# A 256-token trunk of gated convolution, MLPs and state-space layer

A Trainium2 kernel in Tile, and a series of changes to it. Each change is traced through the code, then its result is given.

`run_steps` walks a list of weight steps; each step's fp32 `raw` tile (3 slots) is fetched on the sync queue and split by half into `hi` and `lo` tiles (4 slots each), which TensorE multiplies into PSUM accumulators. ScalarE rounds `hi`, and VectorE or GpSimd subtracts to form `lo`. At the step `self.barrier` the hook `begin` runs the first blocks of the state-space layer: `ssm_front` projects and transposes chunks, `ssm_scan` runs the recurrence on VectorE, and `ssm_back` adds the state's share and applies Gelu. Tables `W`, `M`, `R` and `V` come over the same sync queue as the weights, and `fetch` puts each transfer behind `self.fetched`. Data dependencies are tracked, a slot frees when all accesses to its tile are done, and `behind` adds issue-order edges on one engine.

## The inputs

The reference program's inputs, by name, type and shape:

~~~text
x: float32 [1, 256, 2048]
mix_norm: float32 [2, 2048]
conv_w_in: float32 [1, 2048, 4096]
conv_b_in: float32 [1, 4096]
conv_dw: float32 [1, 31, 2048]
conv_dw_b: float32 [1, 2048]
conv_ln_g: float32 [1, 2048]
conv_ln_b: float32 [1, 2048]
conv_w_out: float32 [1, 2048, 2048]
conv_b_out: float32 [1, 2048]
ssm_lambda_re: float32 [1, 128, 64]
ssm_lambda_im: float32 [1, 128, 64]
ssm_log_dt: float32 [1, 128]
ssm_b_re: float32 [1, 128, 64, 16]
ssm_b_im: float32 [1, 128, 64, 16]
ssm_c_re: float32 [1, 128, 16, 64]
ssm_c_im: float32 [1, 128, 16, 64]
ssm_d: float32 [1, 2048]
ssm_w_glu: float32 [1, 2048, 4096]
mlp_norm: float32 [2, 2048]
mlp_w_up: float32 [2, 2048, 8192]
mlp_w_down: float32 [2, 8192, 2048]
final_norm: float32 [2048]
~~~

## The kernel

This version passes the check below. Parts that the changes do not touch are left out, as marked.

~~~python
from contextlib import ExitStack, nullcontext
import math
import concourse.bass as bass
import concourse.tile as tile
from concourse import mybir
from concourse.masks import make_identity
from concourse._compat import with_exitstack
F32 = mybir.dt.float32
F32R = mybir.dt.float32r
AF = mybir.ActivationFunctionType
ALU = mybir.AluOpType
AX = mybir.AxisListType.X
PSUM = bass.MemoryType.PSUM
DRAM = bass.MemoryType.DRAM
P = 128
EPS = 1e-6
D = 2048
T = 256
KB = D // P
NB = T // P
NS = D // 512
TAPS = 31
PAD = TAPS - 1
G, ST, GC = 128, 64, 16
CH = 8
VW = PAD + T + 2
NQ = 4
EARLY = 4
PACKED = (12, 13, 14, 15)
URGENT = 300
class Trunk:
    def __init__(self, ctx, tc, a, out):
# ... lines 33 to 35 left out
        pool = lambda name, bufs, **k: ctx.enter_context(tc.tile_pool(name=name, bufs=bufs, **k))
# ... lines 37 to 52 left out
    def blk_tile(self, shape, dt=F32, name="blk"):
        return self.blk.tile(shape, dt, tag="blk", name=name)
    def t4(self, shape, name="t4"):
        return self.tmp.tile(shape, F32, tag="t4", name=name)
    def t2(self, shape, name="t2"):
        return self.tmp.tile(shape, F32, tag="t2", name=name, bufs=3)
    def bank(self, shape, name="bank"):
        return self.ms.tile(shape, F32, tag="ms", name=name)
    def acc2(self, name="acc"):
        return self.acc.tile([P, 2, 512], F32, tag="acc", name=name)
    def add(self, view, shape, consume, pre=None):
        self.steps.append((view, shape, consume, pre))
    def add_f(self, w2d, k0, c0, consume, pre=None):
        self.add(w2d[k0 * P:(k0 + 8) * P, c0:c0 + 256].rearrange("(k p) n -> p k n", p=P), [P, 8, 256], consume, pre)
    def add_t(self, w2d, k0, c0, consume, pre=None):
        self.add(w2d[k0 * P:(k0 + 4) * P, c0:c0 + 512].rearrange("(k p) n -> p k n", p=P), [P, 4, 512], consume, pre)
    def fetch(self, out, in_):
        with self.behind(self.fetched) if self.fetched is not None else nullcontext():
            self.fetched = self.nc.sync.dma_start(out=out, in_=in_)
    def load(self, i, half=None):
        view, shape, _, _ = self.steps[i]
        if not half:
            self.raws[i] = self.w.tile(shape, F32, tag="raw", name="raw", bufs=3)
        raw = self.raws[i]
        nk = shape[1] // 2
        k = slice(0, shape[1]) if half is None else slice(half * nk, half * nk + nk)
        if len(shape) == 4:
            for j in range(shape[2]):
                self.fetch(raw[:, k, j, :], view[:, k, j, :])
        else:
            self.fetch(raw[:, k], view[:, k])
        self.loaded = i + 1
    def split(self, h, urgent=True):
        i, half = divmod(h, 2)
        raw = self.raws[i] if half == 0 else self.raws.pop(i)
        nk = raw.shape[1] // 2
        sl = raw[:, half * nk:(half + 1) * nk]
        hi = self.w.tile([P, nk] + list(raw.shape[2:]), F32R, tag="hi", name="hi", bufs=4)
        lo = self.w.tile([P, nk] + list(raw.shape[2:]), F32R, tag="lo", name="lo", bufs=4)
        with self.tc.high_priority(offset=URGENT if urgent else 0):
            self.nc.scalar.activation(hi, sl, AF.Copy)
            eng = self.nc.gpsimd if i in self.pool_lo else self.nc.vector
            ins = eng.tensor_tensor(out=lo, in0=sl, in1=hi.bitcast(F32), op=ALU.subtract)
            if i in self.pool_lo:
                self.pool_ins = ins
        self.parts[h] = (hi, lo)
    def after(self, n, fn):
        self.pending.append([n, fn])
    def tick(self):
        for e in self.pending:
            e[0] -= 1
        due = [e for e in self.pending if e[0] <= 0]
        self.pending = [e for e in self.pending if e[0] > 0]
        for e in due:
            e[1]()
    def pop_bg(self, budget):
        self.credit += budget
        while self.credit > 0 and self.bg:
            c, fn = self.bg.pop(0)
            fn()
            self.credit -= c
        if not self.bg:
            self.credit = 0
    def flush(self):
        self.pop_bg(1e9)
        self.credit = 0
    def run_steps(self):
        n = 2 * len(self.steps)
        ns = 0
        for h in range(n):
            i, half = divmod(h, 2)
            while self.loaded < min(len(self.steps), i + 4):
                self.load(self.loaded)
            _, _, consume, pre = self.steps[i]
            if i == self.barrier and half == 0:
                pre()
                self.barrier = pre = None
                with self.behind(self.sq), self.behind(self.fronts):
                    while ns < h + 4:
                        self.split(ns, False)
                        ns += 1
            while ns < min(n, h + 4, n if self.barrier is None else 2 * self.barrier):
                self.split(ns)
                ns += 1
            if half == 0 and pre is not None:
                pre()
            hi, lo = self.parts.pop(h)
            consume(hi, lo, half)
            self.tick()
            self.pop_bg(self.rate)
        while self.pending:
            self.tick()
    def keep_warm(self, n, after):
        ps = self.bank([P, P], name="warm")
        with self.behind(after):
            for _ in range(n):
                self.nc.tensor.matmul(ps, lhsT=self.ident, rhs=self.ident, start=True, stop=True)
    def mm_f(self, accs, xT, hi, lo, k0, first, last):
        mm = self.nc.tensor.matmul
        for kk in range(4):
            x = xT(k0 + kk)
            for m in range(2):
                c = slice(m * P, (m + 1) * P)
                mm(accs[m], lhsT=hi[:, kk, c], rhs=x, start=first and kk == 0, stop=False)
                mm(accs[m][:, 0:T], lhsT=lo[:, kk, c], rhs=x[:, 0, :], start=False, stop=last and kk == 3)
    def mm_g(self, accs, xT, hi, lo, k0, first, last):
        mm = self.nc.tensor.matmul
        for kk in range(4):
            x = xT(k0 + kk)
            for m in range(2):
                c = slice(m * P, (m + 1) * P)
                mm(accs[m], lhsT=hi[:, kk, c], rhs=x[:, 0, :], start=first and kk == 0, stop=False)
                mm(accs[m], lhsT=hi[:, kk, c], rhs=x[:, 1, :], start=False, stop=False)
                mm(accs[m], lhsT=lo[:, kk, c], rhs=x[:, 0, :], start=False, stop=last and kk == 3)
    def mm_t(self, acc, act, hi, lo, first, last):
        mm = self.nc.tensor.matmul
        for kk in range(2):
            ak = act(kk)
            for b in range(NB):
                t = slice(b * P, (b + 1) * P)
                mm(acc[:, b, :], lhsT=ak[:, 0, t], rhs=hi[:, kk, :], start=first and kk == 0, stop=False)
                mm(acc[:, b, :], lhsT=ak[:, 0, t], rhs=lo[:, kk, :], start=False, stop=False)
                self.mm_last = mm(acc[:, b, :], lhsT=ak[:, 1, t], rhs=hi[:, kk, :], start=False, stop=last and kk == 1)
    def hsplit(self, raw, hi, lo):
        self.nc.scalar.activation(hi, raw, AF.Copy)
        self.nc.vector.tensor_tensor(out=lo, in0=raw, in1=hi.bitcast(F32), op=ALU.subtract)
    def new_hT(self):
        self.hT2 = [self.blk_tile([P, 8, 2, T], F32R, name="hT") for _ in range(2)]
    def hT(self, k):
        return self.hT2[k // 8][:, k % 8]
    def to_features(self, src, g, k0, n):
        nc = self.nc
        for k in range(k0, k0 + n, 2):
            ps = self.bank([P, 2, T], name="xt")
            for kk in range(2):
                for b in range(NB):
                    nc.tensor.transpose(ps[:, kk, b * P:(b + 1) * P], src[:, b, (k + kk) * P:(k + kk + 1) * P], self.ident)
            for kk in range(2):
                gk = g[:, k + kk:k + kk + 1]
                h = self.hT(k + kk)
                nc.scalar.activation(h[:, 0, :], ps[:, kk, :], AF.Copy, scale=gk)
                nc.vector.scalar_tensor_tensor(out=h[:, 1, :], in0=ps[:, kk, :], scalar=gk,
                                               in1=h[:, 0, :].bitcast(F32), op0=ALU.mult, op1=ALU.subtract)
    def sumsq(self, ssq, n, both=False):
        for b in range(NB):
            junk = self.t2([P, 512], name="junk")
            x, acc = self.x[:, b, n * 512:(n + 1) * 512], ssq[:, b, n:n + 1]
            if both and b == 1:
                self.nc.vector.scalar_tensor_tensor(out=junk, in0=x, scalar=1.0, in1=x, op0=ALU.mult, op1=ALU.mult,
                                                    accum_out=acc)
            else:
                self.sq = self.nc.scalar.activation(junk, x, AF.Square, accum_out=acc)
    def new_ssq(self):
        return self.small.tile([P, NB, NS], F32, tag="ssq", name="ssq")
    def rstd_tok(self, ssq):
        ss = self.small.tile([P, NB], F32, tag="ss", name="ss")
        self.nc.vector.tensor_reduce(out=ss, in_=ssq, axis=AX, op=ALU.add)
        return self.pow_rstd(ss, 1.0 / D)
    def pow_rstd(self, ss, scale):
        nc = self.nc
        m = self.small.tile([P, NB], F32, tag="ssm", name="ssm")
        nc.vector.tensor_scalar(out=m, in0=ss, scalar1=scale, scalar2=EPS, op0=ALU.mult, op1=ALU.add)
        r = self.small.tile([P, NB], F32, tag="rstd", name="rstd")
        self.pow_ins = nc.gpsimd.tensor_tensor(out=r, in0=m, in1=self.mhalf, op=ALU.pow)
        return r
    def bcast_tok(self, col, copy=True):
        nc = self.nc
        dg = self.small.tile([P, T], F32, tag="dg", name="dg")
        self.dg = nc.vector.tensor_scalar(out=dg[:, 0:P], in0=self.ident, scalar1=col[:, 0:1], scalar2=None, op0=ALU.mult)
        nc.scalar.activation(dg[:, P:T], self.ident, AF.Copy, scale=col[:, 1:2])
        ps = self.bank([P, 1, T], name="bc")
        nc.tensor.matmul(ps[:, 0, :], lhsT=self.ones, rhs=dg, start=True, stop=True)
        if not copy:
            return ps
        sb = self.small.tile([P, 1, T], F32, tag="bcs", name="bcs", bufs=1)
        nc.vector.tensor_copy(out=sb, in_=ps)
        return sb
    def setup(self):
        nc, a, const = self.nc, self.a, self.const
        m0 = self.small.tile([KB, P], F32, tag="dg", name="m0")
        nc.scalar.dma_start(out=m0, in_=a["mix_norm"][0].rearrange("(k p) -> k p", p=P))
        self.x = const.tile([P, NB, D], F32, name="x")
# ... lines 235 to 239 left out
        self.ident = const.tile([P, P], F32, name="ident")
        make_identity(nc, self.ident)
        self.ones = const.tile([P, P], F32, name="ones")
        nc.vector.memset(self.ones, 1.0)
        self.mhalf = const.tile([P, NB], F32, name="mhalf")
        nc.vector.memset(self.mhalf, -0.5)
        self.mix0 = const.tile([P, KB], F32, name="mix0")
# ... lines 247 to 270 left out
        self.vecs = const.tile([P, P], F32, name="vecs")
        nc.vector.tensor_copy(out=self.vecs[:, 0:r], in_=ps[:, 0:r])
        self.dw = const.tile([P, KB, 32], F32, name="dw")
# ... lines 274 to 278 left out
        self.m32 = const.tile([P, 32], F32, name="m32")
        nc.vector.tensor_reduce(out=self.m32, in_=self.ident.rearrange("p (q c) -> p c q", c=32), axis=AX, op=ALU.add)
        self.q4 = const.tile([P, P], F32, name="q4")
# ... lines 282 to 288 left out
    def packed_taps(self):
# ... lines 290 to 293 left out
        def prep():
            dp = self.t2([P, n, 4, 8], name="dp")
            for r in range(4):
                for g in range(4):
                    nc.vector.tensor_copy(out=dp[32 * r:32 * r + 32, :, g, :],
                                          in_=self.dw[32 * g:32 * g + 32, PACKED[0]:, r::4])
            for i in range(n):
                self.after(1 + 8 * i, lambda i=i: block(dp[:, i], i))
        def block(dp, i):
            with self.behind(self.pool_ins):
                nc.gpsimd.tensor_tensor(
                    out=self.wpk[:, i], in0=dp.rearrange("p g q -> p (g q)").unsqueeze(2).broadcast_to([P, 32, 32]),
                    in1=self.m32.unsqueeze(1).broadcast_to([P, 32, 32]), op=ALU.mult)
        self.after(16, prep)
    def behind(self, ins):
        return self.tc.issue_after(getattr(ins, "ins", ins))
    def vec(self, name):
        r, n = self.vcol[name]
        return self.vecs[:, r:r + n]
    def conv_in(self):
# ... lines 314 to 318 left out
        for c in range(KB):
            for kc in range(2):
                def consume(hi, lo, half, c=c, kc=kc):
                    if kc == 0 and half == 0:
                        st["acc"] = self.acc2()
                    A = st["acc"][:, :, 0:T]
                    hi, lo = (t.rearrange("p k h c -> p k (h c)") for t in (hi, lo))
                    self.mm_g([A[:, 0], A[:, 1]], self.hT, hi, lo, kc * 8 + half * 4,
                              kc == 0 and half == 0, kc == 1 and half == 1)
                    if kc == 1 and half == 1:
                        self.gate(c, A)
# ... lines 330 to 332 left out
    def vb(self, c):
        return self.vT2[c // 8][:, c % 8, :]
    def cblk(self, c):
        return self.vb(c)[:, PAD:PAD + T]
    def cblks(self, c, n):
        return self.vT2[c // 8][:, c % 8:c % 8 + n, PAD:PAD + T]
    def gate(self, c, A):
        nc = self.nc
        b_in = self.vec("b_in")
        t = self.tmp.tile([P, 2, T], F32, tag="ga", name="ga", bufs=2)
# ... lines 343 to 351 left out
    def depthwise_packed(self, c):
        nc = self.nc
        i = PACKED.index(c)
        R = self.R[:, i % 3]
        last = c == KB - 1
        if last:
# ... lines 358 to 365 left out
            warm = self.small.tile([P, 1], F32, tag="ld", name="ld")
            self.warm = nc.scalar.activation(warm, R[:, 0, 0:1], AF.Silu)
        else:
            vd = self.dram.tile([P, VW], F32, name=f"vd{i}")
            nc.scalar.dma_start(out=vd, in_=self.vb(c))
            def fetch():
                for r in range(4):
                    nc.scalar.dma_start(out=R[32 * r:32 * r + 32],
                                        in_=vd.rearrange("(g c) t -> c g t", g=4)[:, :, r:r + T + 28])
            self.after(1, fetch)
        def products(ps, q0, q1):
            for q in range(q0, q1):
                for g in range(4):
                    nc.tensor.matmul(ps[32 * g:32 * g + 32, :], lhsT=self.wpk[:, i, 8 * g + q, :],
                                     rhs=R[:, g, 4 * q:4 * q + T], start=q == 0, stop=q == 7, skip_group_check=True)
        def finish(ps):
            dwb = self.vec("dw_b")[:, c:c + 1]
            if last:
                self.stt(self.cblk(c), ps, dwb, self.shift, ALU.add, ALU.subtract)
            else:
                nc.scalar.activation(self.cblk(c), ps, AF.Identity, bias=dwb)
        def run(q=8):
            ps = self.acc2(f"pk{c}")[:, 0, 0:T] if i % 2 else self.bank([P, T], name=f"pk{c}")
            products(ps, 0, q)
            if q < 8:
                self.ln_feed(c - 1)
                products(ps, q, 8)
            finish(ps)
            if c < KB - 2:
                self.ln_feed(c)
# ... lines 396 to 426 left out
    def colsum(self, out, cs, src, first):
        mm = self.nc.tensor.matmul
        for i, c in enumerate(cs):
            q = c % 4
            mm(out[32 * q:32 * q + 32], lhsT=self.ones[:, 0:32], rhs=src(i), start=first and c < 4, stop=True,
               skip_group_check=True)
# ... lines 433 to 447 left out
    def ln_shift(self):
# ... lines 449 to 453 left out
        self.shift = self.const.tile([P, T], F32, name="shift")
# ... lines 455 to 457 left out
    def centre(self, c, n):
        nc = self.nc
        v = self.cblks(c, n)
        nc.vector.tensor_tensor(out=v, in0=v, in1=self.shift.unsqueeze(1).broadcast_to([P, n, T]), op=ALU.subtract)
        sq = self.t4([P, n, T], name="sq")
        nc.scalar.activation(sq, v, AF.Square)
        cs = range(c, c + n)
        self.colsum(self.stat[:, 0, :], cs, lambda i: self.cblk(cs[i]), True)
        self.colsum(self.stat[:, 1, :], cs, lambda i: sq[:, i, :], False)
# ... lines 467 to 479 left out
    def ln_finish(self):
# ... lines 481 to 494 left out
        s2 = self.small.tile([P, NB], F32, tag="ld2", name="ld2")
        nc.scalar.activation(s2, lst[:, 0, :], AF.Square)
        var = self.small.tile([P, NB], F32, tag="lv", name="lv")
        self.stt(var, lst[:, 1, :], float(D), s2, ALU.mult, ALU.subtract)
        rt = self.small.tile([P, NB], F32, tag="rstd", name="rstd")
# ... lines 500 to 503 left out
        def centred(k):
            self.stt(self.cblks(k, 2), self.cblks(k, 2), float(D), tot.unsqueeze(1).broadcast_to([P, 2, T]),
                     ALU.mult, ALU.subtract)
# ... lines 507 to 525 left out
    def conv_out(self):
        w = self.a["conv_w_out"][0]
        st = {}
        def pre():
            self.flush()
            self.ln_finish()
            self.rate = 2.5
            bo = self.blk_tile([P, D], name="bo")
            self.nc.gpsimd.dma_start(out=bo, in_=self.a["conv_b_out"].broadcast_to([P, D]))
            for n in range(NS):
                s = slice(n * 512, (n + 1) * 512)
                self.nc.gpsimd.tensor_tensor(out=self.x[:, :, s], in0=self.x[:, :, s],
                                             in1=bo[:, s].unsqueeze(1).broadcast_to([P, NB, 512]), op=ALU.add)
            self.ssm_prep()
        for n in range(NS):
            for kc in range(4):
                def consume(hi, lo, half, n=n, kc=kc):
                    if half == 0 and kc == 0:
                        st["acc"] = self.acc2()
# ... lines 545 to 557 left out
                self.add_t(w, kc * 4, n * 512, consume, pre if n == 0 and kc == 0 else None)
    def add_x(self, acc, n, apart=False):
        s = self.x[:, :, n * 512:(n + 1) * 512]
        for b in (slice(0, 1), slice(1, 2)) if apart else (slice(0, 2),):
            self.nc.vector.tensor_tensor(out=s[:, b], in0=s[:, b], in1=acc[:, b], op=ALU.add)
    def feed(self, n, ssq, g):
        self.sumsq(ssq, n)
        self.after(2, lambda: self.to_features(self.x, self.vec(g), 4 * n, 4))
        if n == NS - 1:
            def fin():
                self.rstdB = self.bcast_tok(self.rstd_tok(ssq))
            self.after(4, fin)
    def mlp(self, layer, last_slice, hooks=None):
        w_up, w_dn = self.a["mlp_w_up"][layer], self.a["mlp_w_down"][layer]
        nsl = self.DF // 1024
        rT = {}
        def up(s):
            for q in range(4):
                for kc in range(2):
                    def consume(hi, lo, half, q=q, kc=kc):
                        if kc == 0 and half == 0:
                            if q == 0:
                                rT[s] = self.blk_tile([P, 8, 2, T], F32R, name="rT")
                            rT["acc"] = self.acc2()
                        A = rT["acc"]
                        self.mm_f([A[:, 0], A[:, 1]], self.hT, hi, lo, kc * 8 + half * 4,
                                  kc == 0 and half == 0, kc == 1 and half == 1)
                        if kc == 1 and half == 1:
                            if s == 0 and q == 1 and layer == 0:
                                self.rate = 2.5
                            if s == 0 and q == 0:
                                self.after(1, lambda: self.relu2(A, rT[s], 2 * q))
                            else:
                                self.relu2(A, rT[s], 2 * q)
                    self.add_f(w_up, kc * 8, s * 1024 + q * 256, consume)
        def down(s):
            for n in range(NS):
                for kc in range(2):
                    def consume(hi, lo, half, n=n, kc=kc):
                        if kc == 0 and half == 0:
                            rT["acc"] = self.acc2()
                        k0 = kc * 4 + half * 2
                        self.mm_t(rT["acc"], lambda kk: rT[s][:, k0 + kk], hi, lo,
                                  kc == 0 and half == 0, kc == 1 and half == 1)
                        if kc == 1 and half == 1:
                            self.add_x(rT["acc"], n, s == nsl - 1 and n == NS - 1)
                            if s == nsl - 1:
                                last_slice(n)
                    self.add_t(w_dn, s * 8 + kc * 4, n * 512, consume, (hooks or {}).get((nsl - 1 - s, n, kc)))
        up(0)
        for s in range(1, nsl):
            up(s)
            down(s - 1)
        down(nsl - 1)
# ... lines 612 to 622 left out
    def tt(self, out, a, b, op):
        self.nc.vector.tensor_tensor(out=out, in0=a, in1=b, op=op)
    def ts(self, out, a, s1, op0, s2=None, op1=None):
        if s2 is None:
            self.nc.vector.tensor_scalar(out=out, in0=a, scalar1=s1, scalar2=None, op0=op0)
        else:
            self.nc.vector.tensor_scalar(out=out, in0=a, scalar1=s1, scalar2=s2, op0=op0, op1=op1)
    def stt(self, out, a, s, b, op0, op1):
        return self.nc.vector.scalar_tensor_tensor(out=out, in0=a, scalar=s, in1=b, op0=op0, op1=op1)
# ... lines 632 to 647 left out
    def ptt(self, out, a, b, op):
        self.nc.gpsimd.tensor_tensor(out=out, in0=a, in1=b, op=op)
    def cmul(self, o_re, o_im, a, b, t, tt=None):
        tt = tt or self.tt
        tt(o_re, a[0], b[0], ALU.mult)
        tt(t, a[1], b[1], ALU.mult)
        tt(o_re, o_re, t, ALU.subtract)
        tt(o_im, a[0], b[1], ALU.mult)
        tt(t, a[1], b[0], ALU.mult)
        tt(o_im, o_im, t, ALU.add)
    def ssm_prep(self):
# ... lines 659 to 661 left out
        self.Wd = self.dram.tile([P, G, P], F32, name="Wd")
        self.Kd = self.dram.tile([G, GC, 15 * GC], F32, name="Kd")
        self.Vd = self.dram.tile([P, G, P], F32, name="Vd")
        self.Bd = self.dram.tile([G, 2, ST, GC], F32, name="Bd")
        self.Rd = self.dram.tile([P, NQ, 1024], F32, name="Rd")
        self.xs = self.dram.tile([T, D], F32, name="xs")
        dma = nc.gpsimd.dma_start
        s = {}
        def loads():
# ... lines 671 to 673 left out
            s["v"] = self.tmp.tile([P, 3, ST], F32, tag="lam", name="lam", bufs=1)
# ... lines 675 to 677 left out
            s["g"] = self.tmp.tile([P, GC], F32, tag="g1", name="g1", bufs=1)
# ... lines 679 to 685 left out
            dtau = self.small.tile([P, CH], F32, tag="dtau", name="dtau", bufs=1)
            nc.vector.tensor_reduce(out=dtau, in_=i3.rearrange("p j t -> p t j"), axis=AX, op=ALU.add)
            self.rowsel = const.tile([P, CH, GC], F32, name="rowsel")
            nc.vector.tensor_copy(out=self.rowsel, in_=dtau[:, ::-1].unsqueeze(2).broadcast_to([P, CH, GC]))
            self.selj = const.tile([P, 16], F32, name="selj")
# ... lines 691 to 699 left out
            self.dgl = const.tile([P, 16, 2], F32, name="dgl")
            nc.vector.tensor_copy(out=self.dgl, in_=ps)
        def anchored():
            with self.behind(self.pool_ins), self.behind(self.warm):
                loads()
        add(2, anchored)
        def base():
# ... lines 707 to 734 left out
            u8 = s["u8"] = self.tmp.tile([P, 3, ST], F32, tag="u8", name="u8", bufs=1)
# ... lines 736 to 754 left out
            kk = s["k"] = self.tmp.tile([P, 2, ST], F32, tag="kk", name="kk", bufs=1)
# ... lines 756 to 793 left out
        def turns():
# ... lines 795 to 799 left out
            self.m8 = const.tile([P, ST], F32, name="m8")
            nc.vector.tensor_copy(out=self.m8, in_=ps[:, 2, :])
            u = s["u"] = self.small.tile([P, 2, ST], F32, tag="u8", name="u8", bufs=1)
            nc.vector.tensor_copy(out=u, in_=ps[:, 0:2, :])
        add(3, turns)
        def turn(B):
            R = self.t4([P, 2, 16, 32], name="R")
# ... lines 807 to 831 left out
        def cload():
            cr = s["cr"] = self.blk_tile([P, 16, 3, ST], name="cr")
            for i, src in enumerate((a["ssm_c_re"][0], a["ssm_c_im"][0], a["ssm_c_re"][0])):
                dma(out=cr[:, :, i, :], in_=src.rearrange("(k g) c p -> (g c) k p", g=8))
            self.sgn = self.small.tile([P, 1], F32, tag="sgn", name="sgn", bufs=1)
            nc.vector.memset(self.sgn[0:64], 1.0)
            nc.vector.memset(self.sgn[64:128], -1.0)
            s["c12"] = self.blk_tile([P, 2, G, GC], name="c12")
        add(4, cload)
        add(8, lambda: None)
        def ctrans(k):
            for i in range(2):
                ps = self.bank([P, 4, P], name="ct")
                for kk in range(4):
                    nc.tensor.transpose(ps[:, kk, :], s["cr"][:, k + kk, i:i + 2, :].rearrange("p i x -> p (i x)"), self.ident)
                o = s["c12"][:, i, 8 * k:8 * k + 32, :].rearrange("p g c -> p (g c)")
                nc.scalar.activation(o, ps.rearrange("p k x -> p (k x)"), AF.Copy, scale=-1.0 if i else self.sgn)
        for k in range(0, 16, 4):
            add(6, lambda k=k: ctrans(k))
        def bload():
            s["bv"] = self.blk_tile([P, 2, 2048], name="bv")
            s["b"] = s["bv"][:, 0, :]
            for h in range(0, G, 32):
                dma(out=s["b"][:, h * GC:(h + 32) * GC].rearrange("p (g c) -> p g c", c=GC),
                    in_=self.Bd[h:h + 32].rearrange("g i p c -> (i p) g c"))
        add(6, bload)
        def vstage(k):
            vs = s["bv"][:, 1, 0:1152].rearrange("p (g d c) -> p g d c", d=9, c=GC)
            g = slice(8 * k, 8 * k + 8)
            c = [s["c12"][:, i, g, :].unsqueeze(2).broadcast_to([P, 8, 8, GC]) for i in range(2)]
            p = [s[x][:, g, :].unsqueeze(3).broadcast_to([P, 8, 8, GC]) for x in ("pr", "pi")]
            t = self.t4([P, 8, 8, GC], name="vt")
            v = vs[:, :, 1:9, :]
            self.ptt(v, c[0], p[0], ALU.mult)
            self.ptt(t, c[1], p[1], ALU.mult)
            self.ptt(v, v, t, ALU.add)
            nc.scalar.activation(vs[:, :, 0, :], s["c12"][:, 0, g, :], AF.Copy)
            dma(out=self.Vd[:, g, :], in_=v.rearrange("p g d c -> p g (d c)"))
        def kstage(k):
            vs = s["bv"][:, 1, 0:1152].rearrange("p (g x) -> p g x", x=9 * GC)
            bs = s["bv"].rearrange("p i x -> p (i x)")
            ps = self.bank([P, 2, P], name="kp")
            for gl in range(8):
                q, hh = gl % 4, gl // 4
                nc.tensor.matmul(ps[32 * q:32 * q + 32, hh, :], lhsT=bs[:, (8 * k + gl) * GC:(8 * k + gl + 2) * GC],
                                 rhs=vs[:, gl, 0:P], start=hh == 0, stop=hh == 1, skip_group_check=True)
            ks = self.t2([P, 2, P], name="ks")
            nc.scalar.activation(ks, ps, AF.Copy)
            for j in range(2):
                self.stt(ks[:, j, 0:GC], self.m32[:, 0:GC], self.dgl[:, k, j:j + 1], ks[:, j, 0:GC], ALU.mult, ALU.add)
# ... lines 882 to 887 left out
    def end_prep(self):
        self.flush()
    def ssm_slice(self, n):
        nc = self.nc
        if n == 0:
            self.ssq = self.new_ssq()
            self.chunks = []
            self.xJ = self.blk_tile([P, NQ, CH, P], name="xJ")
        self.sumsq(self.ssq, n, n == NS - 1)
        s = slice(n * 512, (n + 1) * 512)
        xsv = self.xs.rearrange("(b p) c -> p b c", p=P)
        nc.scalar.dma_start(out=xsv[:, :, s], in_=self.x[:, :, s])
        rows = self.xs.rearrange("(j t) c -> j t c", t=CH)
        for q in range(NQ):
            c0 = n * 512 + q * P
            nc.gpsimd.dma_start(out=self.xJ[32 * q:32 * q + 32, n], in_=rows[:, :, c0:c0 + P])
        def chunks():
            xr = self.t4([P, 8, CH, GC], name="xr")
            o, x = xr.rearrange("p g t c -> p t g c")[:, ::-1], self.xJ[:, n].rearrange("p t (g c) -> p t g c", c=GC)
            if n < 2:
                nc.gpsimd.tensor_copy(out=o, in_=x)
            else:
                nc.scalar.activation(o, x, AF.Copy)
            for g in range(0, 8, 4):
                ps = self.bank([P, 4, P], name="ut")
                for gg in range(4):
                    nc.tensor.transpose(ps[:, gg, :], xr[:, g + gg].rearrange("p t c -> p (t c)"), self.ident)
                nc.scalar.activation(self.xJ[:, n, g:g + 4, :], ps, AF.Copy)
        self.chunks.append(chunks)
        if n < 2:
            self.after(4, chunks)
    def table(self, kind, B):
        if kind == "R":
            t = self.t4([P, 2, 16, 32], name="R")
            self.fetch(t.rearrange("p i g j -> p (i g j)"), self.Rd[:, B])
        else:
            t = self.blk_tile([P, 32, P], name=kind + "t")
        if kind in "WV":
            src = self.Wd if kind == "W" else self.Vd
            for h in range(0, 32, 16):
                self.fetch(t[:, h:h + 16, :], src[:, 32 * B + h:32 * B + h + 16, :])
        elif kind == "M":
            base = self.Kd[32 * B:32 * B + 32]
            for d in range(CH):
                self.fetch(t[d * GC:(d + 1) * GC], base[:, :, d * GC:d * GC + P].rearrange("g c x -> c g x"))
        self.tables[kind, B] = t
    def ssm_start(self):
        nc = self.nc
        r = self.rstd_tok(self.ssq)
        rs = self.small.tile([P, NB, 16], F32, tag="rs", name="rs", bufs=1)
        for b in range(NB):
            self.ts(rs[:, b], self.selj, r[:, b:b + 1], ALU.mult)
        ps = self.bank([P, 32], name="rj")
        self.keep_warm(18, self.mm_last)
        self.rj = nc.tensor.matmul(ps, lhsT=self.rowsel.rearrange("p t c -> p (t c)"),
                                   rhs=rs.rearrange("p b j -> p (b j)"), start=True, stop=True)
        self.rJ = self.small.tile([P, 32], F32, tag="rJ", name="rJ", bufs=1)
        self.scaled = nc.vector.tensor_copy(out=self.rJ, in_=ps)
        warm = self.small.tile([P, 1], F32, tag="ld", name="ld")
        nc.scalar.activation(warm, r[:, 0:1], AF.Gelu_apprx_tanh)
        self.S = self.blk_tile([P, 4, 2, 16, 32], name="S")
        for i in range(2):
            nc.gpsimd.memset(self.S[:, i, :, :, 0], 0.0)
        self.X = {}
    def ssm_front(self, B):
        nc = self.nc
        U = self.xJ[:, B]
        with self.behind(self.scaled):
            for g in range(0, 8, 4):
                u = U[:, g:g + 4, :].rearrange("p g (q j) -> p (g q) j", j=32)
                ins = nc.vector.tensor_tensor(out=u, in0=u, in1=self.rJ.unsqueeze(1).broadcast_to([P, 16, 32]), op=ALU.mult)
        if B < 2:
            self.fronts = self.scaled = ins
        W = self.tables.pop(("W", B))
        X = self.t4([P, 2, 8, ST], name="X")
        for g in range(8):
            if g % 4 == 0:
                A = self.bank([P, 4, 2, ST], name="xw")
            for q in range(NQ):
                nc.tensor.matmul(A[32 * q:32 * q + 32, g % 4], lhsT=U[:, g, 32 * q:32 * q + 32],
                                 rhs=W[:, 8 * q + g, :], start=g % 4 == 0, stop=g % 4 == 3, skip_group_check=True)
            if g % 4 == 3:
                nc.scalar.activation(X[:, :, g - 3:g + 1, :].rearrange("p i g x -> p g i x"), A, AF.Copy)
        ps = [self.bank([P, 4, NQ, 32], name="xtr") for _ in range(2)]
        for i in range(2):
            for g in range(4):
                nc.tensor.transpose(ps[i][:, g].rearrange("p q j -> p (q j)"),
                                    X[:, i, 2 * g:2 * g + 2, :].rearrange("p g x -> p (g x)"), self.ident)
        self.X[B] = ps
    def ssm_scan(self, B):
        nc = self.nc
        ps, R = self.X.pop(B), self.tables.pop(("R", B))
        S, t = self.S[:, B % 2], self.S[:, 2:4]
        m = self.t2([P, 16, 32], name="m")
        with self.behind(self.pow_ins):
            nc.gpsimd.tensor_copy(out=m, in_=self.m8[:, 16 * B:16 * B + 16].unsqueeze(2).broadcast_to([P, 16, 32]))
            nc.gpsimd.memset(m[:, :, 0], 0.0)
        ps = [p.rearrange("p g q j -> p q g j")[:, :, :, 0:31] for p in ps]
        re = lambda x: x.rearrange("p (q g) j -> p q g j", q=NQ)[:, :, :, 1:32]
        c, s = re(R[:, 0]), re(R[:, 1])
        t1, t2 = re(t[:, 0, 0]), re(t[:, 1, 0])
        self.tt(re(S[:, 0]), c, ps[0], ALU.mult)
        self.tt(t1, s, ps[1], ALU.mult)
        self.tt(re(S[:, 1]), c, ps[1], ALU.mult)
        self.tt(t2, s, ps[0], ALU.mult)
        self.tt(re(S[:, 0]), re(S[:, 0]), t1, ALU.add)
        self.tt(re(S[:, 1]), re(S[:, 1]), t2, ALU.subtract)
        flat = lambda x: x.rearrange("p g j -> p (g j)")
        for i in range(2):
            nc.vector.tensor_tensor_scan(out=flat(S[:, i]), data0=flat(m), data1=flat(S[:, i]), initial=0.0,
                                         op0=ALU.mult, op1=ALU.add)
        b = lambda i: R[:, i].unsqueeze(1).broadcast_to([P, 2, 16, 32])
        self.tt(t[:, 0], b(0), S, ALU.mult)
        self.tt(t[:, 1], b(1), S, ALU.mult)
        SS = self.t4([P, 16, 2, 32], name="SS")
        for h in range(2):
            r = slice(64 * h, 64 * h + 64)
            self.tt(SS[0:64, :, h, :], t[r, 0, 0], t[r, 1, 1], ALU.subtract)
            self.scaled = nc.vector.tensor_tensor(out=SS[64:128, :, h, :], in0=t[r, 0, 1], in1=t[r, 1, 0], op=ALU.add)
        return SS
    def ssm_local(self, B):
        nc = self.nc
        M = self.tables.pop(("M", B))
        if B < 2:
            A = self.acc2()
            A = self.mv[B] = [A[:, h].rearrange("p (g t c) -> p g t c", g=4, c=GC) for h in range(2)]
        else:
            A = self.mv[B] = [self.bank([P, 4, CH, GC], name="mv") for _ in range(2)]
        U = self.xJ[:, B]
        for g in range(8):
            for q in range(NQ):
                nc.tensor.matmul(A[g // 4][32 * q:32 * q + 32, g % 4], lhsT=U[:, g, 32 * q:32 * q + 32],
                                 rhs=M[:, 8 * q + g, :], start=g % 4 == 0, stop=False, skip_group_check=True)
    def ssm_back(self, B):
        nc = self.nc
        SS = self.ssm_scan(B)
        V = self.tables.pop(("V", B))
        A = self.mv.pop(B)
        y = self.t4([P, CH, 8, GC], name="y")
        for g in range(8):
            for q in range(NQ):
                nc.tensor.matmul(A[g // 4][32 * q:32 * q + 32, g % 4], lhsT=SS[:, 4 * q + g // 2, g % 2, :],
                                 rhs=V[:, 8 * q + g, :], start=False, stop=g % 4 == 3, skip_group_check=True)
            if g % 4 == 3:
                nc.scalar.activation(y[:, :, g - 3:g + 1, :].rearrange("p t g c -> p g t c"), A[g // 4], AF.Gelu_apprx_tanh)
        if B % 2 == 0:
            self.yT.append(self.blk_tile([P, 8, 2, T], F32R, name="yT"))
        Y = [self.bank([P, 4, P], name="yt") for _ in range(2)]
        for t in range(CH):
            nc.tensor.transpose(Y[t // 4][:, t % 4], y[:, t].rearrange("p g c -> p (g c)"), self.ident)
        k = (B % 2) * 4
        for hh in range(2):
            src = Y[hh].rearrange("p t (q j) -> p q j t", q=NQ)
            hi, lo = (self.yT[-1][:, k:k + 4, i, :].rearrange("p q (j t) -> p q j t", t=CH)[:, :, :, 4 * hh:4 * hh + 4]
                      for i in range(2))
            self.hsplit(src, hi, lo)
    def glu(self):
        w = self.a["ssm_w_glu"][0]
        st = {}
        self.yT = []
        get = self.table
        def begin():
            self.mv = {}
            self.ssm_start()
            self.ssm_front(0)
            get("W", 2)
            self.ssm_local(0)
            get("M", 1)
            get("R", 1)
            self.ssm_front(1)
            with self.behind(self.rj), self.behind(self.sq):
                self.chunks[2]()
            self.ssm_back(0)
            get("V", 1)
            with self.behind(self.rj), self.behind(self.sq):
                self.chunks[3]()
            self.ssm_front(2)
            get("W", 3)
            self.ssm_local(1)
            get("M", 2)
            get("R", 2)
            self.ssm_back(1)
            get("V", 2)
        def more(B):
            if B == 1:
# ... lines 1073 to 1075 left out
            if B == 1:
                get("M", 3)
                get("R", 3)
            if B < 3:
                self.ssm_back(B + 1)
            if B == 1:
                get("V", 3)
        self.barrier = len(self.steps)
        for n in range(NS):
            for B in range(NQ):
                for h in (1, 0):
                    def consume(hi, lo, half, n=n, B=B, h=h):
# ... lines 1088 to 1092 left out
                        self.mm_t(st[h], lambda kk: self.yT[B // 2][:, k0 + kk], hi, lo,
                                  B == 0 and half == 0, B == NQ - 1 and half == 1)
# ... lines 1095 to 1097 left out
                        if B == NQ - 1 and half == 1 and h == 0:
# ... lines 1099 to 1101 left out
                            self.feed(n, st["ssq"], "mlp1")
                    pre = None
                    if n == 0 and h == 1:
                        pre = begin if B == 0 else (lambda B=B: more(B))
                    self.add_t(w, B * 4, h * D + n * 512, consume, pre)
    def glu_out(self, n, val, g):
        s = self.x[:, :, n * 512:(n + 1) * 512]
        self.tt(g, val, g, ALU.mult)
        self.tt(s, s, g, ALU.add)
    def final_slice(self, n):
        nc = self.nc
        if n == 0:
            self.ssq = self.new_ssq()
            self.gF = self.blk_tile([P, D], name="gF")
            nc.gpsimd.dma_start(out=self.gF, in_=self.a["final_norm"].unsqueeze(0).broadcast_to([P, D]))
        s = slice(n * 512, (n + 1) * 512)
        last = n == NS - 1
        self.sumsq(self.ssq, n, last)
        r = self.rstd_tok(self.ssq) if last else None
        self.tt(self.x[:, :, s], self.x[:, :, s], self.gF[:, s].unsqueeze(1).broadcast_to([P, NB, 512]), ALU.mult)
        if last:
            for n in range(NS):
                s = slice(n * 512, (n + 1) * 512)
                self.ts(self.x[:, 0, s], self.x[:, 0, s], r[:, 0:1], ALU.mult)
                nc.scalar.activation(self.x[:, 1, s], self.x[:, 1, s], AF.Copy, scale=r[:, 1:2])
                self.store_x(n)
    def store_x(self, n):
        s = slice(n * 512, (n + 1) * 512)
        self.nc.sync.dma_start(out=self.out[:, :, s], in_=self.x[:, :, s])
    def build(self, stop=None):
# ... lines 1132 to 1138 left out
        if stop == "conv":
            self.feed = store
            self.ssm_prep = lambda: None
            return self.run_steps()
        if stop == "mlp0":
            self.ssm_prep = lambda: None
            self.mlp(0, store)
            return self.run_steps()
        self.tables = {}
        def first():
            self.end_prep()
            self.table("W", 0)
        get = lambda *k: lambda: self.table(*k)
        self.mlp(0, self.ssm_slice, {(1, 0, 1): first, (1, 1, 1): get("W", 1), (1, 2, 1): get("M", 0), (0, 0, 0): get("V", 0),
                                     (0, 2, 0): get("R", 0)})
        self.glu()
        if stop == "ssm":
            self.feed = lambda n, ssq, g, f=self.feed: f(n, ssq, g) if g == "mlp0" else self.store_x(n)
            return self.run_steps()
        self.mlp(1, self.final_slice)
        self.run_steps()
@with_exitstack
def trunk_kernel(ctx: ExitStack, tc: tile.TileContext, a, out, stop=None):
    Trunk(ctx, tc, a, out).build(stop)
_OUT = ((1, T, D), "float32")
def kernel(**inputs):
    import numpy as np
    import concourse.bacc as bacc
    from concourse.bass_utils import run_bass_kernel_spmd
    nc = bacc.Bacc("TRN2", target_bir_lowering=False, num_devices=1)
    arrays, aps = {}, {}
    for name, value in inputs.items():
        a = np.ascontiguousarray(value)
        arrays[f"in_{name}_dram"] = a
        aps[name] = nc.dram_tensor(f"in_{name}_dram", a.shape, mybir.dt.from_np(a.dtype), kind="ExternalInput").ap()
    out = nc.dram_tensor("out_0_dram", _OUT[0], mybir.dt.from_np(np.dtype(_OUT[1])), kind="ExternalOutput").ap()
    with tile.TileContext(nc, schedule_with_timeline_sim=True) as tc:
        trunk_kernel(tc, aps, out)
    r = run_bass_kernel_spmd(nc, [arrays], core_ids=[0])
    return r.results[0]["out_0_dram"]
~~~

## The check

Each version is built for the chip and then run in the instruction-level simulator with its race detector on. The run must end, and the outputs must be finite and agree with the reference within bounds. A version can fail by a data race (a PSUM bank conflict among them), a semaphore race, a deadlock, NaN or inf, wrong values, a read of memory that it has not written, or a refusal by the build. The simulator fills memory that was never written with NaN and refuses most reads of bytes that still belong to an earlier tile. Tile gives a tile its slot at its first write; tiles of one tag take their slots in the order in which the code first writes them, while other ready work may be reordered; a deadlock over slots is found when the kernel is built.

## Change 1, to the kernel above

This one passes the check and is taken as given; a later change starts from it.

~~~diff
--- before.py
+++ after.py
@@ -127,7 +127,7 @@
             if i == self.barrier and half == 0:
                 pre()
                 self.barrier = pre = None
-                with self.behind(self.sq), self.behind(self.fronts):
+                with self.behind(self.sq), self.behind(self.scaled):
                     while ns < h + 4:
                         self.split(ns, False)
                         ns += 1
@@ -903,11 +903,9 @@
             nc.gpsimd.dma_start(out=self.xJ[32 * q:32 * q + 32, n], in_=rows[:, :, c0:c0 + P])
         def chunks():
             xr = self.t4([P, 8, CH, GC], name="xr")
-            o, x = xr.rearrange("p g t c -> p t g c")[:, ::-1], self.xJ[:, n].rearrange("p t (g c) -> p t g c", c=GC)
-            if n < 2:
-                nc.gpsimd.tensor_copy(out=o, in_=x)
-            else:
-                nc.scalar.activation(o, x, AF.Copy)
+            eng = nc.gpsimd if n < 2 else nc.vector
+            eng.tensor_copy(out=xr.rearrange("p g t c -> p t g c")[:, ::-1],
+                            in_=self.xJ[:, n].rearrange("p t (g c) -> p t g c", c=GC))
             for g in range(0, 8, 4):
                 ps = self.bank([P, 4, P], name="ut")
                 for gg in range(4):
@@ -938,11 +936,10 @@
         for b in range(NB):
             self.ts(rs[:, b], self.selj, r[:, b:b + 1], ALU.mult)
         ps = self.bank([P, 32], name="rj")
-        self.keep_warm(18, self.mm_last)
         self.rj = nc.tensor.matmul(ps, lhsT=self.rowsel.rearrange("p t c -> p (t c)"),
                                    rhs=rs.rearrange("p b j -> p (b j)"), start=True, stop=True)
         self.rJ = self.small.tile([P, 32], F32, tag="rJ", name="rJ", bufs=1)
-        self.scaled = nc.vector.tensor_copy(out=self.rJ, in_=ps)
+        nc.vector.tensor_copy(out=self.rJ, in_=ps)
         warm = self.small.tile([P, 1], F32, tag="ld", name="ld")
         nc.scalar.activation(warm, r[:, 0:1], AF.Gelu_apprx_tanh)
         self.S = self.blk_tile([P, 4, 2, 16, 32], name="S")
@@ -952,12 +949,11 @@
     def ssm_front(self, B):
         nc = self.nc
         U = self.xJ[:, B]
-        with self.behind(self.scaled):
-            for g in range(0, 8, 4):
-                u = U[:, g:g + 4, :].rearrange("p g (q j) -> p (g q) j", j=32)
-                ins = nc.vector.tensor_tensor(out=u, in0=u, in1=self.rJ.unsqueeze(1).broadcast_to([P, 16, 32]), op=ALU.mult)
-        if B < 2:
-            self.fronts = self.scaled = ins
+        for g in range(0, 8, 4):
+            u = U[:, g:g + 4, :].rearrange("p g (q j) -> p (g q) j", j=32)
+            ins = nc.vector.tensor_tensor(out=u, in0=u, in1=self.rJ.unsqueeze(1).broadcast_to([P, 16, 32]), op=ALU.mult)
+        if B == 1:
+            self.scaled = ins
         W = self.tables.pop(("W", B))
         X = self.t4([P, 2, 8, ST], name="X")
         for g in range(8):
@@ -1003,7 +999,7 @@
         for h in range(2):
             r = slice(64 * h, 64 * h + 64)
             self.tt(SS[0:64, :, h, :], t[r, 0, 0], t[r, 1, 1], ALU.subtract)
-            self.scaled = nc.vector.tensor_tensor(out=SS[64:128, :, h, :], in0=t[r, 0, 1], in1=t[r, 1, 0], op=ALU.add)
+            self.tt(SS[64:128, :, h, :], t[r, 0, 1], t[r, 1, 0], ALU.add)
         return SS
     def ssm_local(self, B):
         nc = self.nc
~~~

## Change 2, on top of change 1

This one passes the check and is taken as given; a later change starts from it.

~~~diff
--- before.py
+++ after.py
@@ -142,11 +142,6 @@
             self.pop_bg(self.rate)
         while self.pending:
             self.tick()
-    def keep_warm(self, n, after):
-        ps = self.bank([P, P], name="warm")
-        with self.behind(after):
-            for _ in range(n):
-                self.nc.tensor.matmul(ps, lhsT=self.ident, rhs=self.ident, start=True, stop=True)
     def mm_f(self, accs, xT, hi, lo, k0, first, last):
         mm = self.nc.tensor.matmul
         for kk in range(4):
@@ -172,7 +167,7 @@
                 t = slice(b * P, (b + 1) * P)
                 mm(acc[:, b, :], lhsT=ak[:, 0, t], rhs=hi[:, kk, :], start=first and kk == 0, stop=False)
                 mm(acc[:, b, :], lhsT=ak[:, 0, t], rhs=lo[:, kk, :], start=False, stop=False)
-                self.mm_last = mm(acc[:, b, :], lhsT=ak[:, 1, t], rhs=hi[:, kk, :], start=False, stop=last and kk == 1)
+                mm(acc[:, b, :], lhsT=ak[:, 1, t], rhs=hi[:, kk, :], start=False, stop=last and kk == 1)
     def hsplit(self, raw, hi, lo):
         self.nc.scalar.activation(hi, raw, AF.Copy)
         self.nc.vector.tensor_tensor(out=lo, in0=raw, in1=hi.bitcast(F32), op=ALU.subtract)
~~~

## Change 3, on top of change 2

~~~diff
--- before.py
+++ after.py
@@ -898,9 +898,11 @@
             nc.gpsimd.dma_start(out=self.xJ[32 * q:32 * q + 32, n], in_=rows[:, :, c0:c0 + P])
         def chunks():
             xr = self.t4([P, 8, CH, GC], name="xr")
-            eng = nc.gpsimd if n < 2 else nc.vector
-            eng.tensor_copy(out=xr.rearrange("p g t c -> p t g c")[:, ::-1],
-                            in_=self.xJ[:, n].rearrange("p t (g c) -> p t g c", c=GC))
+            o, x = xr.rearrange("p g t c -> p t g c")[:, ::-1], self.xJ[:, n].rearrange("p t (g c) -> p t g c", c=GC)
+            if n < 2:
+                nc.gpsimd.tensor_copy(out=o, in_=x)
+            else:
+                nc.scalar.activation(o, x, AF.Copy)
             for g in range(0, 8, 4):
                 ps = self.bank([P, 4, P], name="ut")
                 for gg in range(4):
~~~

The change makes `chunks` copy `xJ` into `xr` by a ScalarE activation for slices two and three, in place of the VectorE copy. Two things are to be checked: whether that activation, traced behind `self.rj` and `self.sq`, can run without a cycle over the `t4` slots, and whether it writes the same reversed view of `xr` before the transposes read it.

`behind` adds edges only on the engine of its instruction. `self.rj` is a matmul, so the new activation gets one edge, behind `self.sq`. That is the `Square` for `b` = 0 of slice 3, traced before the barrier step, and it reads `x` and nothing from `begin`. First writes of `t4` run `X` 0, `R` 1, `X` 1, `xr` 2. `R` 1 is fetched behind the `raw` of step i+3, which needs one of 3 slots and so the splits of step i. Their `hi` activations stand behind `self.sq`, their subtractions behind the product in `ssm_front(1)`, and neither writes `t4`. The splits can issue while `xr` 2 has no slot, so no circle forms.

`o` is the view `[:, ::-1]` over t, so index t of 8 lands at 7 − t, the view that the replaced copy wrote. `AF.Copy` without scale or bias passes the fp32 values through. The transposes read `xr[:, g + gg]` and wait for that write. The activation into `xJ[:, n, g:g + 4, :]` reads their `ps`, so it also follows the copy's reads of `xJ`.

Verdict: it passes the check.

Result: the version passed the check.

## Change 4, to the kernel above

~~~diff
--- before.py
+++ after.py
@@ -127,7 +127,7 @@
             if i == self.barrier and half == 0:
                 pre()
                 self.barrier = pre = None
-                with self.behind(self.sq), self.behind(self.fronts):
+                with self.behind(self.sq), self.behind(self.scaled):
                     while ns < h + 4:
                         self.split(ns, False)
                         ns += 1
~~~

The change anchors the barrier splits behind `self.scaled` in place of `self.fronts`. Two things are to be checked: whether the instruction in `self.scaled` when `begin` returns can finish without waiting on any of those splits, and whether the `hi` and `lo` tiles, with their `raw` sources, stay valid until the later VectorE subtractions run.

`begin` ends with `self.ssm_back(1)` and `get("V", 2)`, so the last binding of `self.scaled` comes from `ssm_scan(1)`: the addition into `SS[64:128, :, h, :]` with `h` = 1. That scan pops `R` 1, which `get("R", 1)` fetches inside `begin`. `fetch` puts each transfer behind `self.fetched`, and the loop called `self.load` for step i+3 ahead of `pre()`. The `R` 1 fetch therefore stands behind that `raw` load.

Each split reads its `raw` twice, in the activation and in the subtraction, so the tiles stay valid, and they also stay held. The 3 `raw` slots belong to steps i, i+1 and i+2. Splits h to h+3 cover the first two, and their subtractions wait for `ssm_scan(1)`. Step i+2 needs a fifth `hi` tile from 4 slots, which only matmuls after those subtractions release.

The circle closes: the `raw` of step i+3 waits for a subtraction, the subtraction for `ssm_scan(1)`, the scan for `R` 1, and the `R` 1 fetch for the `raw` of step i+3. No order satisfies it, so the build stops in a deadlock.

Verdict: it deadlocks.

Result: the version deadlocked.

~~~text
DeadlockException: Deadlock detected!
Tile raw_9823 (needed by I-9824, InstDMACopy from kernel.py::71) is waiting for a slot of tag 'raw' (without tag= or offset=, a tile's tag is its name) of pool 'w' (bufs=3); all of that tag's slots are held by raw_9697, raw_9755, raw_9786.
Tile hi_10302 (needed by I-10304, InstActivation from kernel.py::93) is waiting for a slot of tag 'hi' (without tag= or offset=, a tile's tag is its name) of pool 'w' (bufs=4); all of that tag's slots are held by hi_10272, hi_10276, hi_10280, hi_10284.
If the tiles on a line above must be live at the same time, raise bufs= for their tag or give some of them another tag.
  line 1175, in kernel: with tile.TileContext(nc, schedule_with_timeline_sim=True) as tc:
~~~

## Change 5, to the kernel above

~~~diff
--- before.py
+++ after.py
@@ -1150,7 +1150,7 @@
             self.table("W", 0)
         get = lambda *k: lambda: self.table(*k)
         self.mlp(0, self.ssm_slice, {(1, 0, 1): first, (1, 1, 1): get("W", 1), (1, 2, 1): get("M", 0), (0, 0, 0): get("V", 0),
-                                     (0, 2, 0): get("R", 0)})
+                                     (0, 2, 0): get("R", 0), (0, 3, 0): get("R", 1)})
         self.glu()
         if stop == "ssm":
             self.feed = lambda n, ssq, g, f=self.feed: f(n, ssq, g) if g == "mlp0" else self.store_x(n)
~~~

The change adds an `mlp` hook at `(0, 3, 0)` that calls `self.table("R", 1)`, while `begin` keeps its own call. Two things are to be checked: whether the `t4` slots serve every `R`, `X`, `xr` and `SS` tile in first-write order without a deadlock, and whether `ssm_scan(1)` pops an `R` tile whose `Rd` fetch is complete.

Hooks are keyed by `(nsl - 1 - s, n, kc)`, so `(0, 3, 0)` fires two steps before the barrier step b. By then `raw` loads reach step b+1, and that load takes the slot freed by the splits of step b−2. The hook's tile follows `R` 0 and `xr` 1 in `t4`; `xr` 1 is released by the transposes of `chunks[1]`, whose data came over the scalar and gpsimd queues. `begin` fetches again and overwrites the entry at `self.tables[kind, B] = t`, so the hook's tile has one access, its own transfer, and its slot frees when that lands. `X` 0, the second `R` 1, `X` 1, `xr` 2 and `SS` 0 then follow with no slot kept from them by that tile.

`ssm_scan(1)` pops the tile from `begin`. Its fetch follows the `raw` of step b+3, which waits for step b's splits. Their subtractions stand behind `self.fronts`, the product in `ssm_front(1)`, which reads `xJ` and `rJ` and no table, so the fetch is reached. The scan's VectorE products wait for the written tile. Both fetches read `self.Rd[:, B]`, after `first` flushed the preparation.

Verdict: it passes the check.

Result: the version passed the check.
